# A change to a kernel

A Trainium2 kernel in raw Bass for eight cores. Each change is traced through the code before it is run; then its result is given, and at the end why.

## The reference

~~~python
import jax, jax.numpy as jnp
from jax import lax
import numpy as np
D_MODEL = 2048
BATCH = 4
SEQ = 8192
DEPTH = 4
HEAD_DIM = 64
D_MIX = D_MODEL
D_ATTN = D_MIX // 2
D_GMLP = D_MIX - D_ATTN
N_Q_HEADS = D_ATTN // HEAD_DIM
N_KV_HEADS = 4
N_GMLP_HEADS = D_GMLP // HEAD_DIM
WINDOW = 128
CHUNK = 128
RMS_EPS = 1e-6
D_KV = N_KV_HEADS * HEAD_DIM
D_IN = D_ATTN + 2 * D_KV + D_ATTN + 3 * D_GMLP
kernel_name = "hybrid_swa_sink_gmlp_parallel_heads"
def _rmsnorm(x, g):
    xf = x.astype(jnp.float32)
    y = xf * lax.rsqrt(jnp.mean(xf * xf, axis=-1, keepdims=True) + RMS_EPS)
    return (y * g.astype(jnp.float32)).astype(x.dtype)
def _alibi_slopes(n):
    return jnp.asarray(2.0 ** (-8.0 * np.arange(1, n + 1) / n), dtype=jnp.float32)
def _band(t, nb):
    B, S, H, D = t.shape
    tb = t.reshape(B, nb, WINDOW, H, D)
    prev = jnp.pad(tb, ((0, 0), (1, 0), (0, 0), (0, 0), (0, 0)))[:, :-1]
    return jnp.concatenate([prev, tb], axis=2)
def _swa_gqa_sinks(q, k, v, sinks, slopes):
    B, S, Hq, Dh = q.shape
    Hkv = k.shape[2]
    G = Hq // Hkv
    nb = S // WINDOW
    qb = q.reshape(B, nb, WINDOW, Hkv, G, Dh)
    kb = _band(k, nb)
    vb = _band(v, nb)
    scores = jnp.einsum('bnqhgd,bnkhd->bnhgqk', qb, kb).astype(jnp.float32) * (Dh ** -0.5)
    qpos = jnp.arange(WINDOW)[:, None] + WINDOW
    kpos = jnp.arange(2 * WINDOW)[None, :]
    dist = qpos - kpos
    in_window = (dist >= 0) & (dist < WINDOW)
    not_pad = (jnp.arange(nb)[:, None] > 0) | (kpos >= WINDOW)
    mask = in_window[None] & not_pad[:, None, :]
    sl = slopes.reshape(Hkv, G)
    alibi = -sl[:, :, None, None] * dist.astype(jnp.float32)[None, None]
    scores = jnp.where(mask[None, :, None, None], scores + alibi[None, None], -jnp.inf)
    sink = sinks.astype(jnp.float32).reshape(Hkv, G)[None, None, :, :, None, None]
    m = jnp.maximum(jnp.max(scores, axis=-1, keepdims=True), sink)
    p = jnp.exp(scores - m)
    p = p / (jnp.sum(p, axis=-1, keepdims=True) + jnp.exp(sink - m))
    out = jnp.einsum('bnhgqk,bnkhd->bnqhgd', p.astype(v.dtype), vb)
    return out.reshape(B, S, Hq * Dh)
def _chunked_sgu(u, v, w_s, b_s):
    B, S, H, C = v.shape
    nc = S // CHUNK
    vc = v.reshape(B, nc, CHUNK, H, C)
    w = jnp.tril(w_s)
    mixed = jnp.einsum('hts,bnshc->bnthc', w, vc) + jnp.transpose(b_s)[None, None, :, :, None]
    return u * mixed.reshape(B, S, H, C)
def setup_inputs(seed: int = 0) -> dict:
    key = jax.random.key(seed)
    ks = jax.random.split(key, 9)
    f32 = jnp.float32
    x = jax.random.normal(ks[0], (BATCH, SEQ, D_MODEL), f32)
    norm_g = 1.0 + 0.02 * jax.random.normal(ks[1], (DEPTH, D_MODEL), f32)
    w_in = jax.random.normal(ks[2], (DEPTH, D_MODEL, D_IN), f32) * (D_MODEL ** -0.5)
    q_norm = 1.0 + 0.02 * jax.random.normal(ks[3], (DEPTH, HEAD_DIM), f32)
    k_norm = 1.0 + 0.02 * jax.random.normal(ks[4], (DEPTH, HEAD_DIM), f32)
    sinks = 0.5 * jax.random.normal(ks[5], (DEPTH, N_Q_HEADS), f32)
    w_s = jax.random.normal(ks[6], (DEPTH, N_GMLP_HEADS, CHUNK, CHUNK), f32) * (0.5 * CHUNK ** -0.5)
    b_s = 1.0 + 0.02 * jax.random.normal(ks[7], (DEPTH, N_GMLP_HEADS, CHUNK), f32)
    w_out = jax.random.normal(ks[8], (DEPTH, D_MIX, D_MODEL), f32) * (0.5 * D_MIX ** -0.5)
    return {"x": x, "norm_g": norm_g, "w_in": w_in, "q_norm": q_norm, "k_norm": k_norm,
            "sinks": sinks, "w_s": w_s, "b_s": b_s, "w_out": w_out}
def reference(x, norm_g, w_in, q_norm, k_norm, sinks, w_s, b_s, w_out):
    B, S, _ = x.shape
    slopes = _alibi_slopes(N_Q_HEADS)
    sizes = [D_ATTN, D_KV, D_KV, D_ATTN, D_GMLP, D_GMLP, D_GMLP]
    cuts = [int(c) for c in np.cumsum(sizes)[:-1]]
    for l in range(DEPTH):
        h = _rmsnorm(x, norm_g[l])
        proj = jnp.einsum('bsd,de->bse', h, w_in[l])
        q, k, v, g_a, z_u, z_v, g_b = jnp.split(proj, cuts, axis=-1)
        q = _rmsnorm(q.reshape(B, S, N_Q_HEADS, HEAD_DIM), q_norm[l])
        k = _rmsnorm(k.reshape(B, S, N_KV_HEADS, HEAD_DIM), k_norm[l])
        v = v.reshape(B, S, N_KV_HEADS, HEAD_DIM)
        attn = _swa_gqa_sinks(q, k, v, sinks[l], slopes) * jax.nn.silu(g_a)
        z_u = jax.nn.gelu(z_u, approximate=False).reshape(B, S, N_GMLP_HEADS, HEAD_DIM)
        z_v = jax.nn.gelu(z_v, approximate=False).reshape(B, S, N_GMLP_HEADS, HEAD_DIM)
        sgu = _chunked_sgu(z_u, z_v, w_s[l], b_s[l]).reshape(B, S, D_GMLP) * jax.nn.silu(g_b)
        mix = jnp.concatenate([attn, sgu], axis=-1)
        x = x + jnp.einsum('bse,ed->bsd', mix, w_out[l])
    return x
~~~

## The kernel

This version passes the check below. Parts that the changes do not touch are left out, as marked.

~~~python
import numpy as np
import concourse.bass as bass
import concourse.mybir as mybir
from concourse.bass_utils import run_bass_kernel_spmd
F32 = mybir.dt.float32
BF16 = mybir.dt.bfloat16
AF = mybir.ActivationFunctionType
ALU = mybir.AluOpType
class Buf:
    __slots__ = ("name", "writers", "readers")
    def __init__(self, name):
        self.name = name
        self.writers = {}
        self.readers = {}
class _Op:
    __slots__ = ("eng", "idx", "fn", "deps", "needs_inc", "is_dma", "sem_key", "sem_val", "milestone")
class Sched:
    ENGS = ("pe", "act", "dve", "pool", "sp")
    def __init__(self, nc):
        self.nc = nc
        self.ops = {e: [] for e in self.ENGS}
        self.dma_count = {}
        self.last_dma = {}
    def _record(self, eng, fn, reads, writes, is_dma=False, key=None, waw=True, chain=True):
        op = _Op()
        op.eng = eng
# ... lines 27 to 61 left out
        return op
    def op(self, eng, fn, reads=(), writes=()):
        return self._record(eng, fn, reads, writes)
    def dma(self, fn, reads=(), writes=(), key=None, eng="sp", waw=True, chain=True):
        return self._record(eng, fn, reads, writes, is_dma=True, key=key, waw=waw, chain=chain)
    def emit(self):
# ... lines 68 to 77 left out
        with ExitStack() as st:
            esem = {e: st.enter_context(nc.semaphore("s_" + e)) for e in self.ENGS}
            dsem = {k: st.enter_context(nc.semaphore("d_%s" % str(k))) for k in self.dma_count}
# ... lines 81 to 83 left out
            def gen(ename):
                def body(eng):
                    waited = {}
                    for op in self.ops[ename]:
                        need = {}
                        for d in op.deps:
# ... lines 90 to 93 left out
                            kk = id(s)
                            if waited.get(kk, 0) >= v:
                                continue
                            if kk not in need or need[kk][1] < v:
                                need[kk] = (s, v)
                        for kk, (s, v) in need.items():
                            eng.wait_ge(s, v)
                            waited[kk] = v
                        inst = op.fn(eng)
# ... lines 103 to 106 left out
                    if ename == "sp":
                        for k, cnt in self.dma_count.items():
                            eng.wait_ge(dsem[k], 16 * cnt)
                return body
            for e in self.ENGS:
# ... lines 112 to 114 left out
D = 2048
DIN = 5632
T = 512
NH = 4
EPS = 1e-6
G_ZU, G_ZV, G_GB, G_K, G_V, G_Q, G_GA, G_OS, G_OA = 0, 4, 8, 12, 13, 14, 18, 22, 26
NG = 30
IN_COL = {"q": 0, "k": 1024, "v": 1280, "ga": 1536, "zu": 2560, "zv": 3584, "gb": 4608}
def _host_consts():
    cm = np.zeros((128, 3, 128), np.float32)
# ... lines 125 to 132 left out
    wgt = np.zeros((128, 4, 2, 4, 128), np.float32)
# ... lines 134 to 140 left out
    return cm, wgt.reshape(128, 4096).astype(np.float32)
def layer_tiles(l, depth, nown):
    first = l + 1 if l < depth - 1 else NH
    n = NH + nown - first
    small = (-n) % 4
    big = (n - 3 * small) // 4
    sizes = [4] * big + [3] * small if l == 0 else [3] * small + [4] * big
    out, b = [], first
    for s in sizes:
        out.append((b, s))
        b += s
    return out
def _main(nc, A, DEPTH, NOWN):
    S = Sched(nc)
    MUL, ADD = ALU.mult, ALU.add
    with ExitStack() as st:
        def sb(name, shape, dt):
            return st.enter_context(nc.sbuf_tensor("m_" + name, shape, dt))
        cm = sb("cm", [128, 3, 128], F32)
        idb = sb("idb", [128, 128], BF16)
        ones_bf = sb("ones_bf", [128, 64], BF16)
        esk = sb("esk", [128, DEPTH, 8], F32)
        qkg = sb("qkg", [128, DEPTH], F32)
        kgn = sb("kgn", [128, DEPTH], F32)
        hv = sb("hv", [128, 1], F32)
        gB = sb("gB", [128, D], F32)
        bias = sb("bias", [128, 8, 128], F32)
        wsT = sb("wsT", [128, 16, 128], BF16)
        wgt = sb("wgt", [128, 4096], BF16)
        xs = [sb("xs%d" % i, [128, D], F32) for i in range(2)]
        xr = [sb("xr%d" % i, [128, D], F32) for i in range(4)]
        hb = [sb("hb%d" % i, [128, D], BF16) for i in range(2)]
        hT = sb("hT", [128, 16, T], BF16)
        zu = sb("zu", [128, 8, T], BF16)
        ga = sb("ga", [128, 8, T], BF16)
# ... lines 176 to 180 left out
        wslot = [sb("wslot%d" % i, [128, 4096], BF16) for i in range(4)]
        cst = [sb("cst%d" % i, [128, 2048], F32) for i in range(2)]
        cb = sb("cb", [128, 2048], BF16)
# ... lines 184 to 189 left out
        pp = [st.enter_context(nc.psum_tensor("pp%d" % i, [128, 1024], F32)) for i in range(4)]
        zv = zvq[:, :].rearrange("p (n f) -> p n f", n=4)
        qT = zvq[:, :].rearrange("p (c t) -> p c t", c=8)
        wgt4 = wgt[:, :].rearrange("p (h m n) -> p h m n", h=4, m=2)
        B = Buf
        Bcm, Bidb, Bones, Besk, Bqkg, Bkgn, Bhv, BgB, Bbias, BwsT, Bwgt = [B(n) for n in
            "cm idb ones esk qkg kgn hv gB bias wsT wgt".split()]
        Bxs = [B("xs%d" % i) for i in range(2)]
        Bxr = [B("xr%d" % i) for i in range(4)]
# ... lines 199 to 206 left out
        Bws = [B("ws%d" % i) for i in range(4)]
        Bcst = [B("cst%d" % i) for i in range(2)]
        Bcb = B("cb")
# ... lines 210 to 215 left out
        PB = [B("bank%d" % i) for i in range(8)]
        Bx = [B("x%d" % i) for i in range(NH + NOWN)]
        Bscr = {}
        def bank(b):
            return pp[b // 2][:, (b % 2) * 512:(b % 2) * 512 + 512]
        def bank16(b):
            return bank(b).bitcast(BF16)
        rot = {"b": 0, "ex": 0, "q": 0, "t": 0, "g": 0}
        def nextbank():
            b = rot["b"] % 8
            rot["b"] += 1
            return b
        def nextpair():
            rot["b"] += rot["b"] % 2
            b = rot["b"] % 8
            rot["b"] += 2
            return b
        def turn(key, n=2):
            u = rot[key] % n
            rot[key] += 1
            return u
        def OP(eng, method, reads, writes, **kw):
            S.op(eng, lambda e: getattr(e, method)(**kw), reads=reads, writes=writes)
        def ACT(reads, writes, out, in_, func, **kw):
            OP("act", "activation", reads, writes, out=out, in_=in_, func=func, **kw)
        def TT(eng, reads, writes, out, in0, in1, op):
            OP(eng, "tensor_tensor", reads, writes, out=out, in0=in0, in1=in1, op=op)
        def MM(reads, writes, out, lhsT, rhs, start, stop):
            S.op("pe", lambda e: e.matmul(out, lhsT=lhsT, rhs=rhs, start=start, stop=stop), reads=reads, writes=writes)
        def TR(reads, writes, out, in_, identity):
            S.op("pe", lambda e: e.transpose(out=out, in_=in_, identity=identity), reads=reads, writes=writes)
        def DMA(key, reads, writes, waw=True, eng="sp", chain=True, **kw):
            S.dma(lambda e: e.dma_start(**kw), reads=reads, writes=writes, key=key, waw=waw, eng=eng, chain=chain)
        wq = []
# ... lines 250 to 258 left out
        wst = {"issued": 0, "used": 0}
        first_use = {}
        for i, k in enumerate(wq):
            first_use.setdefault(k, i)
        def permuted(g):
            return G_Q <= g < G_OS
        def load_half(key, l, g, h, ap, buf):
            reads, writes = [], [buf]
            if g >= G_OS:
                n0 = 512 * ((g - G_OS) % 4)
                v = ap.rearrange("p (e n) -> p e n", e=4)
                if g < G_OA:
                    DMA(key, reads, writes, out=v, in_=A["w_out"][l][1024 + 512 * h:1536 + 512 * h, n0:n0 + 512].rearrange(
                        "(e p) n -> p e n", p=128))
                else:
                    for half in range(2):
                        r0 = (8 * h + 4 * half) * 64
                        DMA(key + "h%d" % half, reads, writes, waw=False, out=v[half * 64:half * 64 + 64],
                            in_=A["w_out"][l][r0:r0 + 256, n0:n0 + 512].rearrange("(e d) n -> d e n", d=64))
                return
            v = ap.rearrange("p (kc n) -> p kc n", kc=8)
            rows = A["w_in"][l][1024 * h:1024 * h + 1024, :]
            if permuted(g):
                o0, gg = (IN_COL["ga"], g - G_GA) if g >= G_GA else (IN_COL["q"], g - G_Q)
                jj, g0 = gg // 2, (2 * gg) % 4
                for r in range(2):
                    c0 = o0 + (8 * jj + 4 * r + g0) * 64
                    DMA(key + "h%d" % r, reads, writes, waw=False, out=v[:, :, r * 128:r * 128 + 128],
                        in_=rows[:, c0:c0 + 128].rearrange("(kc p) n -> p kc n", p=128))
                return
            for name, base in (("zu", G_ZU), ("zv", G_ZV), ("gb", G_GB), ("k", G_K), ("v", G_V)):
                if base <= g < base + (1 if name in "kv" else 4):
                    c0 = IN_COL[name] + 256 * (g - base)
            DMA(key, reads, writes, out=v, in_=rows[:, c0:c0 + 256].rearrange("(kc p) n -> p kc n", p=128))
        def cast_half(eng, g, src, dst, wbuf):
            pairs = []
            if permuted(g):
                s5 = src[0].rearrange("p (kc r c d) -> p kc r c d", kc=8, r=2, c=2)
                d5 = dst.rearrange("p (kc c r d) -> p kc c r d", kc=8, r=2, c=2)
                for r in range(2):
                    pairs.append((d5[:, :, :, r, :], s5[:, :, r, :, :]))
            else:
                pairs.append((dst, src[0]))
            for o, i in pairs:
                if eng == "act":
                    ACT([src[1]], [wbuf], out=o, in_=i, func=AF.Copy)
                else:
                    OP(eng, "tensor_copy", [src[1]], [wbuf], out=o, in_=i)
        D0 = 2 + NG
        def slot_of(i):
            return i % 2 if i < D0 else i % 4
        def direct(i):
            return i < D0 and first_use[wq[i]] == i
        f32slot = [wslot[2][:, :].bitcast(F32), wslot[3][:, :].bitcast(F32)]
        dseq = [i for i in range(len(wq)) if direct(i)]
        dpos = {i: p for p, i in enumerate(dseq)}
        dst = {"load": 0, "cast": 0}
        def staging(p, h):
            return (cst[h][:, :], Bcst[h]) if p % 2 == 0 else (f32slot[h], Bws[2 + h])
        def direct_load():
            p = dst["load"]
            if p >= len(dseq):
                return
            dst["load"] += 1
            l, g = wq[dseq[p]]
            for h in range(2):
                load_half("c%d%d" % (p % 2, h), l, g, h, *staging(p, h))
        def direct_cast():
            p = dst["cast"]
            if p >= len(dseq):
                return
            dst["cast"] += 1
            i = dseq[p]
            l, g = wq[i]
            s = slot_of(i)
            for h in range(2):
                cast_half("dve" if h == 0 else "act", g, staging(p, h), wslot[s][:, 2048 * h:2048 * h + 2048], Bws[s])
            Bscr[(l, g)] = B("scr%d_%d" % (l, g))
            direct_load()
            DMA("wo%d" % s, [Bws[s]], [Bscr[(l, g)]], out=A["scr"][l, g], in_=wslot[s][:, :])
        def issue(i):
            l, g = wq[i]
            s = slot_of(i)
            DMA("w%d" % s, [Bscr[(l, g)]], [Bws[s]], out=wslot[s][:, :], in_=A["scr"][l, g])
        conv = {"list": [], "k": 0, "e": 0, "steps": 1, "due": None, "on": False}
        def conv_tick():
            if conv["due"] is not None:
                l, g, h = conv["due"]
                conv["due"] = None
                Bscr.setdefault((l, g), B("scr%d_%d" % (l, g)))
                DMA("cbo", [Bcb], [Bscr[(l, g)]], waw=False, out=A["scr"][l, g][:, 2048 * h:2048 * h + 2048], in_=cb[:, :])
            if not conv["on"]:
                return
            n, k = len(conv["list"]) + 1, conv["k"]
            conv["e"] += 1
            if k >= n or conv["e"] * n < (k + 1) * conv["steps"]:
                return
            if k >= 1:
                l, g, h = conv["list"][k - 1]
                cast_half("act", g, (cst[(k - 1) % 2][:, :], Bcst[(k - 1) % 2]), cb[:, :], Bcb)
                conv["due"] = (l, g, h)
            if k < n - 1:
                l, g, h = conv["list"][k]
                load_half("c0%d" % (k % 2), l, g, h, cst[k % 2][:, :], Bcst[k % 2])
            conv["k"] += 1
        def next_w():
            i = wst["used"]
            wst["used"] += 1
            ahead = i + 1 if i < D0 else i + 3
            while wst["issued"] <= min(ahead, len(wq) - 1):
                k = wst["issued"]
                if direct(k):
                    direct_cast()
                else:
                    issue(k)
                wst["issued"] += 1
            if i >= D0:
                conv_tick()
            return slot_of(i)
        def xsrc(l, blk):
            if l > 0:
                return A["x_scr"][blk]
            return A["xh"][blk * 128:blk * 128 + 128, :] if blk < NH else A["x"][(blk - NH) * 128:(blk - NH) * 128 + 128, :]
# ... lines 382 to 388 left out
        def prep_load():
            k = ps["load"]
            if k >= len(prep_list):
                return
            ps["load"] += 1
            l, blk, _ = prep_list[k]
            DMA("xs%d" % (k % 2), [Bx[blk]], [Bxs[k % 2]], out=xs[k % 2][:, :], in_=xsrc(l, blk))
        gl = {"l": -1}
        def prep_b():
            k = ps["b"]
            if k >= len(prep_list):
                return
            ps["b"] += 1
            l = prep_list[k][0]
            u = k % 2
            if gl["l"] != l:
                gl["l"] = l
                DMA("gB", [], [BgB], out=gB[:, :], in_=A["norm_g"][l].partition_broadcast(128))
            ACT([Bxs[u]], [Bhb[u], Bstt[u]], out=hb[u][:, :], in_=xs[u][:, :], func=AF.Square, accum_out=stt[u][:, 0:1])
            ACT([Bstt[u]], [Bstt[u]], out=stt[u][:, 1:2], in_=stt[u][:, 0:1], func=AF.Ln, scale=1.0 / D, bias=EPS)
            ACT([Bstt[u]], [Bstt[u]], out=stt[u][:, 0:1], in_=stt[u][:, 1:2], func=AF.Exp, scale=-0.5)
            OP("dve", "scalar_tensor_tensor", [Bxs[u], Bstt[u], BgB], [Bhb[u]], out=hb[u][:, :], in0=xs[u][:, :],
               scalar=stt[u][:, 0:1], in1=gB[:, :], op0=MUL, op1=MUL)
            prep_load()
        def prep_c():
            k = ps["c"]
            if k >= len(prep_list):
                return
            ps["c"] += 1
            n = prep_list[k][2]
            u = k % 2
            for hh in range(2):
                b = nextbank()
                for i in range(8):
                    c = 8 * hh + i
                    TR([Bhb[u], Bidb], [PB[b]], bank16(b)[:, i * 128:i * 128 + 128], hb[u][:, c * 128:c * 128 + 128], idb[:, :])
                ACT([PB[b]], [BhT[n]], out=hT[:, 8 * hh:8 * hh + 8, n * 128:n * 128 + 128],
                    in_=bank16(b).rearrange("p (c t) -> p c t", c=8), func=AF.Copy)
        def layer_consts(l, stage):
            for r in range(2):
                DMA("bias%d" % r, [], [Bbias], waw=(r == 0), out=bias[64 * r:64 * r + 64, :, :],
                    in_=A["b_s"][l].rearrange("(j r) t -> r j t", r=2)[r].partition_broadcast(64))
            for q in range(2):
                DMA("wsf%d" % q, [], [stage[q][1]], out=stage[q][0].rearrange("p (h s) -> p h s", h=8),
                    in_=A["w_s"][l][8 * q:8 * q + 8].rearrange("h t s -> t h s"))
            def rest():
                for hq in range(4):
                    b = nextbank()
                    c = hq // 2
                    for i in range(4):
                        o = (4 * (hq % 2) + i) * 128
                        TR([stage[c][1], Bcm], [PB[b]], bank(b)[:, i * 128:i * 128 + 128], stage[c][0][:, o:o + 128], cm[:, 0, :])
                    TT("dve", [PB[b], Bcm], [BwsT], out=wsT[:, 4 * hq:4 * hq + 4, :],
                       in0=bank(b).rearrange("p (h t) -> p h t", h=4),
                       in1=cm[:, 2, :].unsqueeze(1).to_broadcast([128, 4, 128]), op=MUL)
            return rest
        def proj_B(s, cc, nb):
            b = nextbank()
            w = wslot[s][:, :].rearrange("p (kc n) -> p kc n", kc=16)
            for kc in range(16):
                MM([Bws[s]] + BhT[0:nb], [PB[b]], bank(b)[:, 0:nb * 128], w[:, kc, cc * 128:cc * 128 + 128],
                   hT[:, kc, 0:nb * 128], kc == 0, kc == 15)
            return b
        def proj_A(s, slots):
            b = nextpair()
            pv = pp[b // 2][:, :].rearrange("p (n f) -> p n f", n=4)
            w = wslot[s][:, :].rearrange("p (kc n) -> p kc n", kc=16)
            for i, n in enumerate(slots):
                for kc in range(16):
                    MM([Bws[s], BhT[n]], [PB[b + i // 2]], pv[:, i, :], hT[:, kc, n * 128:n * 128 + 128], w[:, kc, :],
                       kc == 0, kc == 15)
            return b
# ... lines 461 to 486 left out
        def v_out(b, nb, off):
            pb = [PB[b], PB[b + 1]] if nb > 2 else [PB[b]]
            OP("dve", "tensor_copy", pb, [Bvv], out=vv[:, off:off + nb, :],
               in_=pp[b // 2][:, 0:nb * 256].rearrange("p (n f) -> p n f", n=nb))
        def mini(l):
            s = next_w()
            u = head_norm(proj_A(s, [3]), 1)
            s = next_w()
            b = proj_A(s, [3])
            head_T(u, 1, l, None, 0)
            v_out(b, 1, 0)
        def att_S(n, jj):
            banks = [None] * 4
            for m in range(2):
                for hf in range(2):
                    rows = slice(64 * hf, 64 * hf + 64)
                    b = nextbank()
                    MM([BkT] + Bz[4 * jj:4 * jj + 4], [PB[b]], bank(b), kT[rows, jj, (n + m) * 128:(n + m + 1) * 128],
                       qT[rows, 4 * jj:4 * jj + 4, n * 128:(n + 1) * 128], True, True)
                    banks[2 * hf + m] = b
            return banks
        def att_E(n, jj, banks, masked):
            idx = [None] * 4
            for m in range(2):
# ... lines 511 to 522 left out
            return idx
        def att_OL(n, jj, idx):
            bO, bL = nextbank(), nextbank()
            for m in range(2):
# ... lines 527 to 536 left out
            return bO, bL
        def att_post(l, n, jj, mm):
            bO, bL = mm
            u = turn("t")
            for g in range(4):
                ACT([PB[bL], Besk], [Btf[u]], out=tf[u][:, g * 128:g * 128 + 128], in_=bank(bL)[:, g * 128:g * 128 + 128],
                    func=AF.Ln, bias=esk[:, l, 4 * jj + g:4 * jj + g + 1])
            ACT([Btf[u]], [Btf[u]], out=tf[u][:, :], in_=tf[u][:, :], func=AF.Exp, scale=-1.0)
            TT("dve", [PB[bO], Btf[u]], [Btf[u]], out=tf[u][:, :], in0=bank(bO), in1=tf[u][:, :], op=MUL)
            dst = ga[:, 4 * jj:4 * jj + 4, n * 128:(n + 1) * 128]
            TT("pool", [Btf[u], Bga[jj][n]], [Bga[jj][n]], out=dst, in0=tf[u][:, :].rearrange("p (g q) -> p g q", g=4), in1=dst, op=MUL)
        DMA("cm", [], [Bcm], out=cm[:, :, :], in_=A["cmat"][:, :, :])
        prep_load()
        prep_load()
        OP("dve", "tensor_copy", [Bcm], [Bidb], out=idb[:, :], in_=cm[:, 0, :])
        OP("dve", "tensor_copy", [Bcm], [Bones], out=ones_bf[:, :], in_=cm[:, 1, 0:64])
        prep_b()
        prep_c()
        direct_load()
        direct_load()
        prep_b()
        mini(0)
# ... lines 559 to 562 left out
        consts0 = layer_consts(0, [(xr[q][:, 0:1024], Bxr[q]) for q in range(2)])
        for q in range(2):
            DMA("wg%d" % q, [], [Bxr[2 + q]], out=xr[2 + q][:, :], in_=A["wgt"][:, 2048 * q:2048 * q + 2048])
        DMA("hv", [], [Bhv], out=hv[:, :], in_=A["hv"][:, :])
        for r in range(2):
            DMA("qg%d" % r, [], [Bqkg], waw=(r == 0), out=qkg[64 * r:64 * r + 64, :], in_=A["q_norm"].rearrange("l d -> d l"),
                allow_slow_non_contiguous=True)
            DMA("kg%d" % r, [], [Bkgn], waw=(r == 0), out=kgn[64 * r:64 * r + 64, :], in_=A["k_norm"].rearrange("l d -> d l"),
                allow_slow_non_contiguous=True)
            for l in range(DEPTH):
                DMA("es%d" % r, [], [Besk], waw=False, out=esk[64 * r:64 * r + 64, l, :].rearrange("p (j g) -> p j g", j=2),
                    in_=A["sinks"][l].rearrange("(j r g) -> r j g", j=2, r=2)[r].partition_broadcast(64))
        def finish_consts():
            consts0()
            for q in range(2):
                OP("dve", "tensor_copy", [Bxr[2 + q]], [Bwgt], out=wgt[:, 2048 * q:2048 * q + 2048], in_=xr[2 + q][:, :])
            TT("dve", [Bqkg, Bkgn], [Bqkg], out=qkg[:, :], in0=qkg[:, :], in1=kgn[:, :], op=MUL)
        stores = []
        def tile(l, ti, b0, nb, last, prev):
# ... lines 582 to 593 left out
            for g in range(4):
                s = next_w()
                b = proj_A(s, list(range(nb)))
                ACT([PB[b], PB[b + 1]], [Bz[2 * n + g // 2] for n in range(nb)], out=zv[:, 0:nb, g * 256:g * 256 + 256],
                    in_=pp[b // 2][:, 0:nb * 256].rearrange("p (n f) -> p n f", n=nb), func=AF.Gelu)
            if l == 0 and ti == 0:
                finish_consts()
            for n in range(nb):
                DMA("xr%d" % n, [Bx[b0 + n]], [Bxr[n]], out=xr[n][:, :], in_=xsrc(l, b0 + n))
# ... lines 603 to 630 left out
            E = {}
            def unit_S(i):
                n, jj = units[i]
                return att_S(n, jj)
            def unit_E(i, banks):
                n, jj = units[i]
                E[i] = att_E(n, jj, banks, b0 + n == NH)
# ... lines 638 to 662 left out
            units = [(n, jj) for jj in range(2) for n in range(nb)]
            def slot_gen(base, src, bsrc):
                for q in range(4):
                    s = next_w()
                    w = wslot[s][:, :].rearrange("p (e n) -> p e n", e=8)
                    for n in range(nb):
                        b = nextbank()
                        for e in range(8):
                            MM([Bws[s], bsrc(e, n)], [PB[b]], bank(b), src[:, e, n * 128:(n + 1) * 128], w[:, e, :], e == 0, e == 7)
                        xo = xr[n][:, 512 * q:512 * q + 512]
                        TT("dve", [PB[b], Bxr[n]], [Bxr[n]], out=xo, in0=xo, in1=bank(b), op=ADD)
                        yield
            os_slots = slot_gen(G_OS, zu, lambda e, n: Bzu[e])
            conv["on"] = False
            unit_E(1, unit_S(1))
            next(os_slots)
# ... lines 679 to 691 left out
            nprep = last["nprep"]
            rest = None
            if last["layer_end"] and l + 1 < DEPTH:
                rest = layer_consts(l + 1, [(cst[q][:, 0:1024], Bcst[q]) for q in range(2)])
# ... lines 696 to 702 left out
            for i in range(4 * nb):
                next(oa_slots)
                if done < nprep and i >= 1 and (i - 1) % step == 0:
                    prep_c()
                    done += 1
                    if ps["b"] < ps["c"] + min(2, nprep - done):
                        prep_b()
                if rest is not None and i == 2:
                    rest()
            for _ in oa_slots:
                pass
            while done < nprep:
                prep_c()
                done += 1
                if ps["b"] < ps["c"] + min(2, nprep - done):
                    prep_b()
            def flush():
                for n in range(nb):
                    blk = b0 + n
                    dst = A["x_scr"][blk] if l + 1 < DEPTH else A["out"][(blk - NH) * 128:(blk - NH) * 128 + 128, :]
                    DMA("xo%d" % n, [Bxr[n]], [Bx[blk]], out=dst, in_=xr[n][:, :])
            stores.append(flush)
        every = [(l, ti, b0, nb) for l in range(DEPTH) for ti, (b0, nb) in enumerate(layer_tiles(l, DEPTH, NOWN))]
        for k, (l, ti, b0, nb) in enumerate(every):
            if ti == 0 and l + 1 < DEPTH:
                order = [G_K, G_V] + list(range(G_K)) + list(range(G_Q, NG))
                conv.update(list=[(l + 1, g, h) for g in order for h in range(2)], k=0, e=0)
                conv["steps"] = (NG - 4) * sum(1 for q, (_, m) in enumerate(layer_tiles(l, DEPTH, NOWN)) if m == 4 and (l, q) != (0, 0)) - 4
            nxt = every[k + 1] if k + 1 < len(every) else None
            end = nxt is None or nxt[0] != l
            nprep = 0 if nxt is None else nxt[3] + (1 if end else 0)
            tile(l, ti, b0, nb, {"nprep": nprep, "layer_end": end}, every[k - 1][3] if ti > 0 else 0)
# ... lines 735 to 737 left out
def build_nc(NOWN=32, DEPTH=4):
    nc = bass.Bass("TRN2", target_bir_lowering=False)
    A = {}
    def inp(name, shape, dt=F32):
        A[name] = nc.dram_tensor(name, shape, dt, kind="ExternalInput").ap()
# ... lines 743 to 755 left out
    A["out"] = nc.dram_tensor("out", [NOWN * 128, D], F32, kind="ExternalOutput").ap()
    A["scr"] = nc.dram_tensor("scr", [DEPTH, NG, 128, 4096], BF16, kind="Internal").ap()
    A["x_scr"] = nc.dram_tensor("x_scr", [NH + NOWN, 128, D], F32, kind="Internal").ap()
# ... lines 759 to 761 left out
    cm, wgt = _host_consts()
# ... lines 763 to 774 left out
_NC_CACHE = {}
def kernel(x, norm_g, w_in, q_norm, k_norm, sinks, w_s, b_s, w_out):
    NOWN, DEPTH = 32, 4
# ... lines 778 to 782 left out
    key = (NOWN, DEPTH)
    if key not in _NC_CACHE:
# ... lines 785 to 795 left out
~~~

## The check

Each version is built for the chip and then run in the instruction-level simulator with its race detector on. The run must end, and the outputs must be finite and agree with the reference within bounds. A version can fail by a data race, a semaphore race, a deadlock, NaN or inf, wrong values, a read of memory that it has not written, or a refusal by the build. The simulator fills memory that was never written with NaN and refuses most reads of bytes that still belong to an earlier tile.

## Change 1, to the kernel above

~~~diff
--- before.py
+++ after.py
@@ -260,119 +260,176 @@
         first_use = {}
         for i, k in enumerate(wq):
             first_use.setdefault(k, i)
+        PAIRS = [G_K] + list(range(0, G_K, 2)) + list(range(G_Q, G_OS, 2))
+        UNITS = [("in", g, q) for g in PAIRS for q in range(4)] + [("out", g, h) for g in range(G_OS, NG) for h in range(2)]
         def permuted(g):
             return G_Q <= g < G_OS
-        def load_half(key, l, g, h, ap, buf):
-            reads, writes = [], [buf]
-            if g >= G_OS:
-                n0 = 512 * ((g - G_OS) % 4)
-                v = ap.rearrange("p (e n) -> p e n", e=4)
-                if g < G_OA:
-                    DMA(key, reads, writes, out=v, in_=A["w_out"][l][1024 + 512 * h:1536 + 512 * h, n0:n0 + 512].rearrange(
-                        "(e p) n -> p e n", p=128))
+        def load_unit(key, l, unit, ap, buf):
+            kind, g, q = unit
+            v = ap.rearrange("p (e n) -> p e n", e=4)
+            if kind == "in":
+                for name, base, top in (("zu", G_ZU, G_ZV), ("zv", G_ZV, G_GB), ("gb", G_GB, G_K), ("k", G_K, G_Q),
+                                        ("q", G_Q, G_GA), ("ga", G_GA, G_OS)):
+                    if base <= g < top:
+                        c0 = IN_COL[name] + 256 * (g - base)
+                DMA(key, [], [buf], out=v, in_=A["w_in"][l][512 * q:512 * q + 512, c0:c0 + 512].rearrange("(e p) n -> p e n", p=128))
+                return
+            n0 = 512 * ((g - G_OS) % 4)
+            if g < G_OA:
+                DMA(key, [], [buf], out=v, in_=A["w_out"][l][1024 + 512 * q:1536 + 512 * q, n0:n0 + 512].rearrange(
+                    "(e p) n -> p e n", p=128))
+                return
+            for half in range(2):
+                r0 = (8 * q + 4 * half) * 64
+                DMA(key + "h%d" % half, [], [buf], waw=False, out=v[half * 64:half * 64 + 64],
+                    in_=A["w_out"][l][r0:r0 + 256, n0:n0 + 512].rearrange("(e d) n -> d e n", d=64))
+        def cast(eng, src, out, in_, wbuf):
+            if eng == "act":
+                ACT([src], [wbuf], out=out, in_=in_, func=AF.Copy)
+            else:
+                OP(eng, "tensor_copy", [src], [wbuf], out=out, in_=in_)
+        def cast_pair(eng, g, ap, src, dsts):
+            for i, (d, wbuf) in enumerate(dsts):
+                if permuted(g):
+                    s6 = ap.rearrange("p (e r i c d) -> p e r i c d", e=4, r=2, i=2, c=2)
+                    d5 = d.rearrange("p (e c r d) -> p e c r d", e=4, c=2, r=2)
+                    for r in range(2):
+                        cast(eng, src, d5[:, :, :, r, :], s6[:, :, r, i, :, :], wbuf)
                 else:
-                    for half in range(2):
-                        r0 = (8 * h + 4 * half) * 64
-                        DMA(key + "h%d" % half, reads, writes, waw=False, out=v[half * 64:half * 64 + 64],
-                            in_=A["w_out"][l][r0:r0 + 256, n0:n0 + 512].rearrange("(e d) n -> d e n", d=64))
-                return
-            v = ap.rearrange("p (kc n) -> p kc n", kc=8)
-            rows = A["w_in"][l][1024 * h:1024 * h + 1024, :]
-            if permuted(g):
-                o0, gg = (IN_COL["ga"], g - G_GA) if g >= G_GA else (IN_COL["q"], g - G_Q)
-                jj, g0 = gg // 2, (2 * gg) % 4
-                for r in range(2):
-                    c0 = o0 + (8 * jj + 4 * r + g0) * 64
-                    DMA(key + "h%d" % r, reads, writes, waw=False, out=v[:, :, r * 128:r * 128 + 128],
-                        in_=rows[:, c0:c0 + 128].rearrange("(kc p) n -> p kc n", p=128))
-                return
-            for name, base in (("zu", G_ZU), ("zv", G_ZV), ("gb", G_GB), ("k", G_K), ("v", G_V)):
-                if base <= g < base + (1 if name in "kv" else 4):
-                    c0 = IN_COL[name] + 256 * (g - base)
-            DMA(key, reads, writes, out=v, in_=rows[:, c0:c0 + 256].rearrange("(kc p) n -> p kc n", p=128))
-        def cast_half(eng, g, src, dst, wbuf):
-            pairs = []
-            if permuted(g):
-                s5 = src[0].rearrange("p (kc r c d) -> p kc r c d", kc=8, r=2, c=2)
-                d5 = dst.rearrange("p (kc c r d) -> p kc c r d", kc=8, r=2, c=2)
-                for r in range(2):
-                    pairs.append((d5[:, :, :, r, :], s5[:, :, r, :, :]))
-            else:
-                pairs.append((dst, src[0]))
-            for o, i in pairs:
-                if eng == "act":
-                    ACT([src[1]], [wbuf], out=o, in_=i, func=AF.Copy)
+                    cast(eng, src, d.rearrange("p (e n) -> p e n", e=4), ap.rearrange("p (e i n) -> p e i n", e=4, i=2)[:, :, i, :], wbuf)
+        D0 = 2 + NG
+        DOUT = 2 + G_OS
+        def slot_of(i):
+            return i % 2 if DOUT <= i < D0 else i % 4
+        stage_in = [(cst[q][:, :], Bcst[q]) for q in range(2)] + [(xr[q][:, :], Bxr[q]) for q in range(4)]
+        stage_out = stage_in[0:2] + [(wslot[q][:, :].bitcast(F32), Bws[q]) for q in (2, 3)]
+        dun = []
+        for unit in UNITS:
+            if unit == ("in", G_GB, 0):
+                dun.append(("ws", 0, 0))
+            if unit == ("in", G_Q, 0):
+                dun += [("wgt", 0, q) for q in range(2)]
+            dun.append(unit)
+        n_in = sum(1 for u in dun if u[0] != "out")
+        dst = {"load": 0, "cast": 0, "busy": {6: True, 7: True}}
+        def stage_of(p):
+            return p % 6 if p < n_in else (0, 1, 6, 7)[(p - n_in) % 4]
+        def stage(p):
+            k = stage_of(p)
+            return stage_in[k] if k < 6 else stage_out[k - 4]
+        def direct_load():
+            while dst["load"] < len(dun) and not dst["busy"].get(stage_of(dst["load"])):
+                p = dst["load"]
+                dst["load"] += 1
+                k = stage_of(p)
+                dst["busy"][k] = True
+                ap, buf = stage(p)
+                kind, g, q = dun[p]
+                if kind == "ws":
+                    DMA("d%d" % k, [], [buf], out=ap.rearrange("p (h s) -> p h s", h=16), in_=A["w_s"][0].rearrange("h t s -> t h s"))
+                elif kind == "wgt":
+                    DMA("d%d" % k, [], [buf], out=ap, in_=A["wgt"][:, 2048 * q:2048 * q + 2048])
                 else:
-                    OP(eng, "tensor_copy", [src[1]], [wbuf], out=o, in_=i)
-        D0 = 2 + NG
-        def slot_of(i):
-            return i % 2 if i < D0 else i % 4
-        def direct(i):
-            return i < D0 and first_use[wq[i]] == i
-        f32slot = [wslot[2][:, :].bitcast(F32), wslot[3][:, :].bitcast(F32)]
-        dseq = [i for i in range(len(wq)) if direct(i)]
-        dpos = {i: p for p, i in enumerate(dseq)}
-        dst = {"load": 0, "cast": 0}
-        def staging(p, h):
-            return (cst[h][:, :], Bcst[h]) if p % 2 == 0 else (f32slot[h], Bws[2 + h])
-        def direct_load():
-            p = dst["load"]
-            if p >= len(dseq):
-                return
-            dst["load"] += 1
-            l, g = wq[dseq[p]]
-            for h in range(2):
-                load_half("c%d%d" % (p % 2, h), l, g, h, *staging(p, h))
-        def direct_cast():
-            p = dst["cast"]
-            if p >= len(dseq):
-                return
-            dst["cast"] += 1
-            i = dseq[p]
-            l, g = wq[i]
+                    load_unit("d%d" % k, 0, dun[p], ap, buf)
+        def direct_cast(i):
+            g = wq[i][1]
             s = slot_of(i)
-            for h in range(2):
-                cast_half("dve" if h == 0 else "act", g, staging(p, h), wslot[s][:, 2048 * h:2048 * h + 2048], Bws[s])
-            Bscr[(l, g)] = B("scr%d_%d" % (l, g))
-            direct_load()
-            DMA("wo%d" % s, [Bws[s]], [Bscr[(l, g)]], out=A["scr"][l, g], in_=wslot[s][:, :])
+            slots = [s, s + 1] if i < DOUT else [s]
+            left = 4 if i < DOUT else 2
+            while left:
+                p = dst["cast"]
+                dst["cast"] += 1
+                ap, buf = stage(p)
+                kind, gu, q = dun[p]
+                if kind == "ws":
+                    mix_matrices(ap, buf)
+                elif kind == "wgt":
+                    OP("dve", "tensor_copy", [buf], [Bwgt], out=wgt[:, 2048 * q:2048 * q + 2048], in_=ap)
+                elif kind == "in":
+                    cast_pair("dve", g, ap, buf, [(wslot[z][:, 1024 * q:1024 * q + 1024], Bws[z]) for z in slots])
+                    left -= 1
+                else:
+                    cast("dve" if q == 0 else "act", buf, wslot[s][:, 2048 * q:2048 * q + 2048], ap, Bws[s])
+                    left -= 1
+                dst["busy"][stage_of(p)] = False
+                direct_load()
+            for n, z in enumerate(slots):
+                Bscr[(0, g + n)] = B("scr0_%d" % (g + n))
+                DMA("wo%d" % z, [Bws[z]], [Bscr[(0, g + n)]], out=A["scr"][0, g + n], in_=wslot[z][:, :])
         def issue(i):
             l, g = wq[i]
             s = slot_of(i)
             DMA("w%d" % s, [Bscr[(l, g)]], [Bws[s]], out=wslot[s][:, :], in_=A["scr"][l, g])
-        conv = {"list": [], "k": 0, "e": 0, "steps": 1, "due": None, "on": False}
+        conv = {"list": [(l, u) for l in range(1, DEPTH) for u in UNITS], "k": 0, "e": 0, "n": 0, "steps": 1, "loaded": None, "on": False}
+        def conv_cast():
+            if conv["loaded"] is None:
+                return
+            l, unit, k = conv["loaded"]
+            conv["loaded"] = None
+            kind, g, q = unit
+            src, Bsrc = cst[k][:, :], Bcst[k]
+            if kind == "in":
+                if permuted(g):
+                    cast_pair("act", g, src, Bsrc, [(cb[:, 0:1024], Bcb), (cb[:, 1024:2048], Bcb)])
+                else:
+                    cast("act", Bsrc, cb[:, :].rearrange("p (i e n) -> p e i n", i=2, e=4), src.rearrange("p (e i n) -> p e i n", e=4, i=2), Bcb)
+                for n in range(2):
+                    Bscr.setdefault((l, g + n), B("scr%d_%d" % (l, g + n)))
+                DMA("cbo", [Bcb], [Bscr[(l, g)], Bscr[(l, g + 1)]], waw=False, eng="act",
+                    out=A["scr"][l, g:g + 2].rearrange("g p n -> p g n")[:, :, 1024 * q:1024 * q + 1024],
+                    in_=cb[:, :].rearrange("p (g n) -> p g n", g=2))
+            else:
+                cast("act", Bsrc, cb[:, :], src, Bcb)
+                Bscr.setdefault((l, g), B("scr%d_%d" % (l, g)))
+                DMA("cbo", [Bcb], [Bscr[(l, g)]], waw=False, eng="act", out=A["scr"][l, g][:, 2048 * q:2048 * q + 2048], in_=cb[:, :])
         def conv_tick():
-            if conv["due"] is not None:
-                l, g, h = conv["due"]
-                conv["due"] = None
-                Bscr.setdefault((l, g), B("scr%d_%d" % (l, g)))
-                DMA("cbo", [Bcb], [Bscr[(l, g)]], waw=False, out=A["scr"][l, g][:, 2048 * h:2048 * h + 2048], in_=cb[:, :])
             if not conv["on"]:
                 return
-            n, k = len(conv["list"]) + 1, conv["k"]
             conv["e"] += 1
-            if k >= n or conv["e"] * n < (k + 1) * conv["steps"]:
+            if conv["e"] * (len(conv["list"]) + DEPTH) < conv["n"] * conv["steps"]:
                 return
-            if k >= 1:
-                l, g, h = conv["list"][k - 1]
-                cast_half("act", g, (cst[(k - 1) % 2][:, :], Bcst[(k - 1) % 2]), cb[:, :], Bcb)
-                conv["due"] = (l, g, h)
-            if k < n - 1:
-                l, g, h = conv["list"][k]
-                load_half("c0%d" % (k % 2), l, g, h, cst[k % 2][:, :], Bcst[k % 2])
-            conv["k"] += 1
+            conv["n"] += 1
+            conv_cast()
+            if conv["k"] < len(conv["list"]):
+                l, unit = conv["list"][conv["k"]]
+                k = conv["k"] % 2
+                conv["k"] += 1
+                load_unit("c%d" % k, l, unit, cst[k][:, :], Bcst[k])
+                conv["loaded"] = (l, unit, k)
         def next_w():
             i = wst["used"]
             wst["used"] += 1
-            ahead = i + 1 if i < D0 else i + 3
-            while wst["issued"] <= min(ahead, len(wq) - 1):
-                k = wst["issued"]
-                if direct(k):
-                    direct_cast()
+            if i < D0:
+                if i == DOUT:
+                    dst["busy"][6] = dst["busy"][7] = False
+                    direct_load()
+                if i == 0:
+                    ready = [0]
+                elif i < DOUT:
+                    ready = [i + i % 2, i + i % 2 + 2] if i < DOUT - 2 else [DOUT]
                 else:
-                    issue(k)
-                wst["issued"] += 1
-            if i >= D0:
+                    ready = [i + 1] if i + 1 < D0 else []
+                for k in ready:
+                    if k >= DOUT or k >= wst["issued"]:
+                        if k < wst["issued"]:
+                            continue
+                        n = 2 if k < DOUT else 1
+                        if first_use[wq[k]] == k:
+                            direct_cast(k)
+                        else:
+                            for z in range(n):
+                                issue(k + z)
+                        wst["issued"] = k + n
+                if i == D0 - 1:
+                    for k in (D0, D0 + 2, D0 + 3):
+                        issue(k)
+            else:
+                if i == D0:
+                    issue(D0 + 1)
+                    wst["issued"] = D0 + 4
+                while wst["issued"] <= min(i + 3, len(wq) - 1):
+                    issue(wst["issued"])
+                    wst["issued"] += 1
                 conv_tick()
             return slot_of(i)
         def xsrc(l, blk):
@@ -392,7 +449,7 @@
                 return
             ps["load"] += 1
             l, blk, _ = prep_list[k]
-            DMA("xs%d" % (k % 2), [Bx[blk]], [Bxs[k % 2]], out=xs[k % 2][:, :], in_=xsrc(l, blk))
+            DMA("xs%d" % (k % 2), [Bx[blk]], [Bxs[k % 2]], eng="act" if 2 <= k < 7 else "sp", out=xs[k % 2][:, :], in_=xsrc(l, blk))
         gl = {"l": -1}
         def prep_b():
             k = ps["b"]
@@ -424,24 +481,19 @@
                     TR([Bhb[u], Bidb], [PB[b]], bank16(b)[:, i * 128:i * 128 + 128], hb[u][:, c * 128:c * 128 + 128], idb[:, :])
                 ACT([PB[b]], [BhT[n]], out=hT[:, 8 * hh:8 * hh + 8, n * 128:n * 128 + 128],
                     in_=bank16(b).rearrange("p (c t) -> p c t", c=8), func=AF.Copy)
-        def layer_consts(l, stage):
+        def layer_bias(l, eng):
             for r in range(2):
-                DMA("bias%d" % r, [], [Bbias], waw=(r == 0), out=bias[64 * r:64 * r + 64, :, :],
+                DMA("bias%d" % r, [], [Bbias], waw=(r == 0), eng=eng, out=bias[64 * r:64 * r + 64, :, :],
                     in_=A["b_s"][l].rearrange("(j r) t -> r j t", r=2)[r].partition_broadcast(64))
-            for q in range(2):
-                DMA("wsf%d" % q, [], [stage[q][1]], out=stage[q][0].rearrange("p (h s) -> p h s", h=8),
-                    in_=A["w_s"][l][8 * q:8 * q + 8].rearrange("h t s -> t h s"))
-            def rest():
-                for hq in range(4):
-                    b = nextbank()
-                    c = hq // 2
-                    for i in range(4):
-                        o = (4 * (hq % 2) + i) * 128
-                        TR([stage[c][1], Bcm], [PB[b]], bank(b)[:, i * 128:i * 128 + 128], stage[c][0][:, o:o + 128], cm[:, 0, :])
-                    TT("dve", [PB[b], Bcm], [BwsT], out=wsT[:, 4 * hq:4 * hq + 4, :],
-                       in0=bank(b).rearrange("p (h t) -> p h t", h=4),
-                       in1=cm[:, 2, :].unsqueeze(1).to_broadcast([128, 4, 128]), op=MUL)
-            return rest
+        def mix_matrices(ap, buf):
+            for hq in range(4):
+                b = nextbank()
+                for i in range(4):
+                    o = (4 * hq + i) * 128
+                    TR([buf, Bcm], [PB[b]], bank(b)[:, i * 128:i * 128 + 128], ap[:, o:o + 128], cm[:, 0, :])
+                TT("dve", [PB[b], Bcm], [BwsT], out=wsT[:, 4 * hq:4 * hq + 4, :],
+                   in0=bank(b).rearrange("p (h t) -> p h t", h=4),
+                   in1=cm[:, 2, :].unsqueeze(1).to_broadcast([128, 4, 128]), op=MUL)
         def proj_B(s, cc, nb):
             b = nextbank()
             w = wslot[s][:, :].rearrange("p (kc n) -> p kc n", kc=16)
@@ -548,11 +600,22 @@
         DMA("cm", [], [Bcm], out=cm[:, :, :], in_=A["cmat"][:, :, :])
         prep_load()
         prep_load()
+        DMA("hv", [], [Bhv], eng="act", out=hv[:, :], in_=A["hv"][:, :])
+        for r in range(2):
+            DMA("qg%d" % r, [], [Bqkg], waw=(r == 0), eng="act", out=qkg[64 * r:64 * r + 64, :], in_=A["q_norm"].rearrange("l d -> d l"),
+                allow_slow_non_contiguous=True)
+            DMA("kg%d" % r, [], [Bkgn], waw=(r == 0), eng="act", out=kgn[64 * r:64 * r + 64, :], in_=A["k_norm"].rearrange("l d -> d l"),
+                allow_slow_non_contiguous=True)
+        for r in range(2):
+            for l in range(DEPTH):
+                DMA("es%d_%d" % (r, l), [], [Besk], waw=False, eng="act",
+                    out=esk[64 * r:64 * r + 64, l, :].rearrange("p (j g) -> p j g", j=2),
+                    in_=A["sinks"][l].rearrange("(j r g) -> r j g", j=2, r=2)[r].partition_broadcast(64))
+        layer_bias(0, "act")
         OP("dve", "tensor_copy", [Bcm], [Bidb], out=idb[:, :], in_=cm[:, 0, :])
         OP("dve", "tensor_copy", [Bcm], [Bones], out=ones_bf[:, :], in_=cm[:, 1, 0:64])
         prep_b()
         prep_c()
-        direct_load()
         direct_load()
         prep_b()
         mini(0)
@@ -560,23 +623,7 @@
             prep_c()
             if n < 3:
                 prep_b()
-        consts0 = layer_consts(0, [(xr[q][:, 0:1024], Bxr[q]) for q in range(2)])
-        for q in range(2):
-            DMA("wg%d" % q, [], [Bxr[2 + q]], out=xr[2 + q][:, :], in_=A["wgt"][:, 2048 * q:2048 * q + 2048])
-        DMA("hv", [], [Bhv], out=hv[:, :], in_=A["hv"][:, :])
-        for r in range(2):
-            DMA("qg%d" % r, [], [Bqkg], waw=(r == 0), out=qkg[64 * r:64 * r + 64, :], in_=A["q_norm"].rearrange("l d -> d l"),
-                allow_slow_non_contiguous=True)
-            DMA("kg%d" % r, [], [Bkgn], waw=(r == 0), out=kgn[64 * r:64 * r + 64, :], in_=A["k_norm"].rearrange("l d -> d l"),
-                allow_slow_non_contiguous=True)
-            for l in range(DEPTH):
-                DMA("es%d" % r, [], [Besk], waw=False, out=esk[64 * r:64 * r + 64, l, :].rearrange("p (j g) -> p j g", j=2),
-                    in_=A["sinks"][l].rearrange("(j r g) -> r j g", j=2, r=2)[r].partition_broadcast(64))
-        def finish_consts():
-            consts0()
-            for q in range(2):
-                OP("dve", "tensor_copy", [Bxr[2 + q]], [Bwgt], out=wgt[:, 2048 * q:2048 * q + 2048], in_=xr[2 + q][:, :])
-            TT("dve", [Bqkg, Bkgn], [Bqkg], out=qkg[:, :], in0=qkg[:, :], in1=kgn[:, :], op=MUL)
+        TT("dve", [Bqkg, Bkgn], [Bqkg], out=qkg[:, :], in0=qkg[:, :], in1=kgn[:, :], op=MUL)
         stores = []
         def tile(l, ti, b0, nb, last, prev):
             cols = nb * 128
@@ -596,10 +643,11 @@
                 b = proj_A(s, list(range(nb)))
                 ACT([PB[b], PB[b + 1]], [Bz[2 * n + g // 2] for n in range(nb)], out=zv[:, 0:nb, g * 256:g * 256 + 256],
                     in_=pp[b // 2][:, 0:nb * 256].rearrange("p (n f) -> p n f", n=nb), func=AF.Gelu)
-            if l == 0 and ti == 0:
-                finish_consts()
-            for n in range(nb):
-                DMA("xr%d" % n, [Bx[b0 + n]], [Bxr[n]], out=xr[n][:, :], in_=xsrc(l, b0 + n))
+            def load_xr():
+                for n in range(nb):
+                    DMA("xr%d" % n, [Bx[b0 + n]], [Bxr[n]], out=xr[n][:, :], in_=xsrc(l, b0 + n))
+            if not (l == 0 and ti == 0):
+                load_xr()
             for g in range(4):
                 s = next_w()
                 for cc in range(2):
@@ -672,6 +720,8 @@
                         xo = xr[n][:, 512 * q:512 * q + 512]
                         TT("dve", [PB[b], Bxr[n]], [Bxr[n]], out=xo, in0=xo, in1=bank(b), op=ADD)
                         yield
+            if l == 0 and ti == 0:
+                load_xr()
             os_slots = slot_gen(G_OS, zu, lambda e, n: Bzu[e])
             conv["on"] = False
             unit_E(1, unit_S(1))
@@ -692,7 +742,12 @@
             nprep = last["nprep"]
             rest = None
             if last["layer_end"] and l + 1 < DEPTH:
-                rest = layer_consts(l + 1, [(cst[q][:, 0:1024], Bcst[q]) for q in range(2)])
+                conv["on"] = False
+                conv_cast()
+                layer_bias(l + 1, "sp")
+                k = conv["k"] % 2
+                DMA("c%d" % k, [], [Bcst[k]], out=cst[k][:, :].rearrange("p (h s) -> p h s", h=16), in_=A["w_s"][l + 1].rearrange("h t s -> t h s"))
+                rest = (cst[k][:, :], Bcst[k])
                 prep_c()
                 prep_b()
                 mini(l + 1)
@@ -708,7 +763,7 @@
                     if ps["b"] < ps["c"] + min(2, nprep - done):
                         prep_b()
                 if rest is not None and i == 2:
-                    rest()
+                    mix_matrices(*rest)
             for _ in oa_slots:
                 pass
             while done < nprep:
@@ -723,11 +778,9 @@
                     DMA("xo%d" % n, [Bxr[n]], [Bx[blk]], out=dst, in_=xr[n][:, :])
             stores.append(flush)
         every = [(l, ti, b0, nb) for l in range(DEPTH) for ti, (b0, nb) in enumerate(layer_tiles(l, DEPTH, NOWN))]
+        conv["steps"] = sum((NG - 4 if k + 1 == len(every) or every[k + 1][0] == l else NG - 8)
+                            for k, (l, ti, b0, nb) in enumerate(every) if nb == 4 and l + 1 < DEPTH and k > 0) - 1
         for k, (l, ti, b0, nb) in enumerate(every):
-            if ti == 0 and l + 1 < DEPTH:
-                order = [G_K, G_V] + list(range(G_K)) + list(range(G_Q, NG))
-                conv.update(list=[(l + 1, g, h) for g in order for h in range(2)], k=0, e=0)
-                conv["steps"] = (NG - 4) * sum(1 for q, (_, m) in enumerate(layer_tiles(l, DEPTH, NOWN)) if m == 4 and (l, q) != (0, 0)) - 4
             nxt = every[k + 1] if k + 1 < len(every) else None
             end = nxt is None or nxt[0] != l
             nprep = 0 if nxt is None else nxt[3] + (1 if end else 0)
~~~

### Trace

1. The hunks in diff order.
 - Weight loading: `load_half`/`cast_half` become `load_unit`/`cast_pair`. One unit is 512 rows by 512 columns, feeding two slots.
 - Staging: cst 0-1 and xr 0-3 for "in" units, then cst and wslot 2-3 for "out" units, tracked by `dst["busy"]`.
 - `slot_of` now gives i % 4 up to DOUT, i % 2 for DOUT..D0-1, then i % 4.
 - `direct_cast` fills two slots per call. `conv` becomes one list over layers 1-3, and its "cbo" stores move to the act queue.
 - `next_w` has a new `ready` list.
 - `prep_load` uses the act queue for k 2..6.
 - `layer_consts` is split into `layer_bias` and `mix_matrices`. Small constants load earlier on act, with keys "es%d_%d".
 - The first tile's xr load moves to just before `os_slots`.
 - At a layer's end w_s goes to `cst[k]`. `conv["steps"]` is computed once.

2. Constants. NG = 30, G_OS = 22, so D0 = 32 and DOUT = 24. `mini(0)` takes uses 0 (K) and 1 (V). The building of `wq` is left out. The printed D0 and DOUT and the printed tile parts are consistent with use i = 2 + g in the first tile, K and V repeating at 14 and 15.

3. Does the unit layout match the old one? For q, columns 256*(g-14) for g = 14 and 16 start at 0 and 512, and 512 columns are eight heads. The old start was head 8jj+4r+g0 with g0 = 0 or 2, which is the order (r, i, c) of `s6`. The destination quarter `1024 * q` holds kc = 4q..4q+3 at 256 columns each. For G_K, 512 columns from 1024 cover k and v. The layout is the same.

4. Is each new operand legal? The casts have a partition dim and at most three free dims, SBUF to SBUF, on DVE or ACT. The new DMAs are issued from SP or ACT, neither casts, and source and destination have the same dtype. No objection here.

5. Are staged bytes loaded before being cast? `dun` has 44 "in" units, one ws and two wgt, so n_in = 47. The first `direct_load()` fills stages 0-5. Each cast frees one stage and calls `direct_load()`, so p + 6 follows p. The out units p = 47, 48 go to cst 0-1. p = 49, 50 stop at busy 6 and 7 until i = 24, when the uses of slots 2 and 3 (i = 22, 23) have been recorded. `direct_cast(25)` then finds them loaded. This staging order holds.

6. Now `next_w` by hand. i = 0: `ready = [0]`, `direct_cast(0)` fills slots [0, 1] with K and V, and issued = 2. Slot 0 is returned and `proj_A(s, [3])` for K is recorded.

7. i = 1: the line is `ready = [i + i % 2, i + i % 2 + 2] if i < DOUT - 2 else [DOUT]`, which gives [2, 4]. For k = 2, `k >= wst["issued"]` holds, so `direct_cast(2)` fills slots 2 and 3, and issued = 4. For k = 4, 4 >= 4 holds, so `direct_cast(4)` runs now. `slot_of(4)` = 0 and `slots = [s, s + 1]` = [0, 1].

8. Is slot 1 still needed at that moment? `next_w` does its casts before `return slot_of(i)`, which returns 1. In `mini`, `s = next_w()` comes first and `b = proj_A(s, [3])` for V comes after. The cast of pair 4 (g = 2 and 3) is therefore recorded before the V matmuls, and covers all four quarters of wslot[1] through `wslot[z][:, 1024 * q:1024 * q + 1024]`. The V matmuls then multiply by zu weights of group 3. Nothing restores V in slot 1 in between.

9. Would buffer tracking prevent it? It orders accesses in recorded order through `Bws[1]`. The cast is recorded earlier, so tracking makes the matmul wait for the cast. The order is enforced, but with the wrong content. No unordered access arises, and the memory is written and finite. The earlier "wo1" store of V reads slot 1 before the cast is allowed to write, so DRAM copies stay right.

10. Does it repeat? i = 2: ready [2, 4], both below issued = 6; slot 2 holds g = 0, correct. i = 3: ready [4, 6]; 6 >= 6, so `direct_cast(6)` fills slots 2 and 3, and slot 3 is returned holding g = 5 in place of g = 1. i = 11: ready [12, 14]; 14 is K's second use, so `issue(14)` and `issue(15)` load slots 2 and 3, and slot 3, meant for g = 9, holds V. i = 19: ready [20, 22], and slot 3 is replaced by the second half of pair 22. i = 21: ready [22, 24]; `direct_cast(24)` has `slots = [0]`, so slot 1 keeps g = 19. The odd uses 1 to 19 read weights four uses ahead. In general, at odd i the second entry is the pair i+3, i+4, and (i+4) % 4 = i % 4.

11. How far does this reach the output? `layer_tiles(0, 4, 32)` has first = 1 and n = 35, giving eight tiles of 4 then one of 3. The first tile is blocks 1..4; block 4 is an owned block, and blocks 1-3 feed later layers. Odd zu, zv, gb, V and some q and ga groups are wrong there, so the error in block 4 is of the size of the mix itself and spreads to following blocks through the attention window.

12. Remaining places. Out uses: at i = 31 slots 0, 2, 3 are issued, and slot 1 waits for i = 32, after use 31 has been recorded; safe. Conversion: `steps` = 182 + 178 + 152 - 1 = 511 with 183 triggers. If every big tile ticks as counted, about 65 occur in layer 0 against 60 units, and about 128 by layer 1's end against 120, so `Bscr` exists before `issue`. The act-queue "cbo" store depends on the ACT cast before it. Whether `_record` and `gen` keep that same-engine wait is in left-out lines, so it is not judged. The xr move goes through `Bxr` after the last "in" cast.

13. Deadlock? Visible dependencies point only to operations recorded earlier, so no cycle appears. No NaN source appears either, since the misplaced weights are ordinary numbers.

14. Weighing. The certain fault is the two-pair lookahead at odd uses in `next_w`: it occurs on every schedule, is fully ordered and yields finite values. The unseen same-engine wait for "cbo" is only a possibility. The forecast is wrong values, beginning with V in `mini(0)`.

Verdict before the run: it gives wrong values (chance of passing: 4 in 100).

### Result

The version gave wrong values.

~~~text
output 0 (4, 8192, 2048): relative error 3.044e-02 (under 2e-2 is asked for); farthest at (3, 4099, 159): -1.1670812368392944 for -0.16249607503414154
~~~

## Trying a fix

Step 7 found it: at odd `i` the second `ready` entry refills slot `i % 4` before its matmuls are recorded. The error 3.044e-02, farthest at (3, 4099, 159), lies in the first owned block of a core's half, which step 11 names. Lookahead has to stop at the pair not sharing that slot.

~~~diff
--- before.py
+++ after.py
@@ -407,5 +407,5 @@
                     ready = [0]
                 elif i < DOUT:
-                    ready = [i + i % 2, i + i % 2 + 2] if i < DOUT - 2 else [DOUT]
+                    ready = [i - i % 2 + 2] if i < DOUT - 2 else [DOUT]
                 else:
                     ready = [i + 1] if i + 1 < D0 else []
~~~

Pair 2 is now filled at use 1, pair 4 at use 2 and pair 22 at use 20, each after both earlier uses of its slots. Slot 0 is refilled for use 24 at use 22. Staging order is kept, and `mix_matrices` is recorded at use 8, ahead of the end of the zv loop. What remains open is a fault the wrong values may have hidden. Chance of passing: 88 in 100.

The patched version passed the check.

The run shows that the patched version's outputs agree with the reference within bounds in the simulator; it was not run on a chip. The patch cures the fault and gives up only the earlier refill at odd uses. In the cause, "at odd `i`" is too wide: at `i` = 21 the second entry, 24, fills slot 0 alone. The 3.044e-02 is the whole output's; only the farthest element is placed, and its core is a guess at left-out lines. In the forecast, "both earlier uses" fails for pair 2, whose slots had none.

## Why change 1 failed

The rule comes from the code: a slot may be refilled only after its last use is recorded, because dependency tracking keeps the recorded order. Before the change, for `i < D0`, the lookahead `i + 1` with `i % 2` slots refilled only the slot of use i-1, already recorded. A chip would execute the same order with the same weights, so it would be harmed (not run).

The trace in hindsight. The forecast before the run was right. Steps 7 and 8 decided it.

False parts:
- Step 1, "feeding two slots" and "fills two slots per call": these hold for the "in" units only; an "out" unit feeds one slot.
- Step 5, "so p + 6 follows p": this fails at the switch to out units; p = 47 and 48 reuse stages 0 and 1, freed by p = 42 and 43.
- Step 11, "some q and ga groups are wrong": ga groups are uses 20 to 23, and the trace's own range ends at 19, so only q groups 15 and 17 join the others.
- Step 12, "183 triggers": 180 units plus DEPTH give 184, and 511 ticks allow 185 triggers.

Steps 2, 9 and 13 lean on left-out lines (`wq`, `_record`, `gen`). The pass of the patched version settles the "cbo" doubt for the simulator only.

To carry over. When a change prefetches into rotating slots in pairs, check at odd and even uses whether the refill is recorded before the current slot's readers; dependency tracking keeps the recorded order even when that order is wrong.
